# A change to a kernel

A Trainium2 kernel in Tile. Each change is traced through the code before it is run; then its result is given, and at the end why.

## The reference

~~~python
import math
import jax, jax.numpy as jnp
from jax import lax
import numpy as np
D_MODEL = 2048
BATCH = 1
SEQ = 512
DEPTH = 1
DEC_BATCH = 1
DEC_SEQ = 1024
PAST_LEN = 128
HEAD_DIM = 64
N_HEADS_A = 16
N_KV_HEADS_A = 4
GROUP_A = N_HEADS_A // N_KV_HEADS_A
WINDOW = 128
BLOCK = 128
N_HEADS_B = 8
D_A = N_HEADS_A * HEAD_DIM
D_KV_A = N_KV_HEADS_A * HEAD_DIM
D_B = N_HEADS_B * 2 * HEAD_DIM
D_MIX = D_A + D_B
SPLIT_WIDTHS = [D_A, D_KV_A, D_KV_A, D_A, D_B, D_B, D_B, D_B]
D_IN_PROJ = sum(SPLIT_WIDTHS)
SPLIT_POINTS = [int(c) for c in np.cumsum(SPLIT_WIDTHS)[:-1]]
NUM_BUCKETS = 32
MAX_DISTANCE = 128
EPS = 1e-6
kernel_name = "hymba_swa_sink_diffattn_t5bias_encoder"
def rms_norm(x, g):
    xf = x.astype(jnp.float32)
    y = xf * lax.rsqrt(jnp.mean(xf * xf, axis=-1, keepdims=True) + EPS)
    return (y * g.astype(jnp.float32)).astype(x.dtype)
def t5_bucket(rel):
    half = NUM_BUCKETS // 2
    max_exact = half // 2
    bucket = jnp.where(rel > 0, half, 0)
    n = jnp.abs(rel)
    nf = jnp.maximum(n, 1).astype(jnp.float32)
    large = max_exact + (jnp.log(nf / max_exact) / math.log(MAX_DISTANCE / max_exact)
                         * (half - max_exact)).astype(jnp.int32)
    large = jnp.minimum(large, half - 1)
    return bucket + jnp.where(n < max_exact, n, large)
def window_gqa(q, k, v, sink, rel_bias_a):
    B, S = q.shape[0], q.shape[1]
    nb = S // BLOCK
    qb = q.reshape(B, nb, BLOCK, N_KV_HEADS_A, GROUP_A, HEAD_DIM)
    pad = ((0, 0), (BLOCK, BLOCK), (0, 0), (0, 0))
    kp = jnp.pad(k, pad).reshape(B, nb + 2, BLOCK, N_KV_HEADS_A, HEAD_DIM)
    vp = jnp.pad(v, pad).reshape(B, nb + 2, BLOCK, N_KV_HEADS_A, HEAD_DIM)
    kb = jnp.concatenate([kp[:, :-2], kp[:, 1:-1], kp[:, 2:]], axis=2)
    vb = jnp.concatenate([vp[:, :-2], vp[:, 1:-1], vp[:, 2:]], axis=2)
    s = jnp.einsum('bnqhgd,bnkhd->bnhgqk', qb, kb).astype(jnp.float32) * (HEAD_DIM ** -0.5)
    qi = jnp.arange(BLOCK)[:, None]
    kj = jnp.arange(3 * BLOCK)[None, :]
    rel = kj - BLOCK - qi
    bias = rel_bias_a[t5_bucket(rel)].astype(jnp.float32)
    bias = bias.transpose(2, 0, 1).reshape(N_KV_HEADS_A, GROUP_A, BLOCK, 3 * BLOCK)
    kpos = jnp.arange(nb)[:, None] * BLOCK - BLOCK + kj
    valid = ((jnp.abs(rel) <= WINDOW)[None]
             & ((kpos >= 0) & (kpos < S))[:, None, :])
    s = jnp.where(valid[None, :, None, None], s + bias, -jnp.inf)
    sink_l = jnp.broadcast_to(sink.astype(jnp.float32).reshape(1, 1, N_KV_HEADS_A, GROUP_A, 1, 1),
                              s.shape[:-1] + (1,))
    p = jax.nn.softmax(jnp.concatenate([s, sink_l], axis=-1), axis=-1)[..., :-1]
    o = jnp.einsum('bnhgqk,bnkhd->bnqhgd', p.astype(v.dtype), vb)
    return o.reshape(B, S, D_A)
def diff_attention(q, k, v, lam, lam_init, subln_g, rel_bias_b):
    B, S = q.shape[0], q.shape[1]
    nb = S // BLOCK
    qb = q.reshape(B, nb, BLOCK, N_HEADS_B, 2, HEAD_DIM).transpose(1, 0, 2, 3, 4, 5)
    kpos = jnp.arange(S)
    scale = HEAD_DIM ** -0.5
    def one_block(args):
        qblk, n = args
        s = jnp.einsum('bqhcd,bkhcd->bhcqk', qblk, k).astype(jnp.float32) * scale
        qpos = n * BLOCK + jnp.arange(BLOCK)
        rel = kpos[None, :] - qpos[:, None]
        bias = rel_bias_b[t5_bucket(rel)].astype(jnp.float32).transpose(2, 0, 1)
        p = jax.nn.softmax(s + bias[None, :, None], axis=-1)
        pd = p[:, :, 0] - lam * p[:, :, 1]
        return jnp.einsum('bhqk,bkhe->bqhe', pd.astype(v.dtype), v)
    o = lax.map(one_block, (qb, jnp.arange(nb)))
    o = o.transpose(1, 0, 2, 3, 4).reshape(B, S, N_HEADS_B, 2 * HEAD_DIM)
    o = rms_norm(o, subln_g) * (1.0 - lam_init)
    return o.reshape(B, S, D_B)
def mixer_layer(x, layer_idx, norm_g, w_in, w_out, sink, lq1, lk1, lq2, lk2, subln_g, rel_bias):
    B, S, _ = x.shape
    h = rms_norm(x, norm_g) @ w_in
    qa, ka, va, ga, qb, kb, vb, gb = jnp.split(h, SPLIT_POINTS, axis=-1)
    oa = window_gqa(qa.reshape(B, S, N_HEADS_A, HEAD_DIM),
                    ka.reshape(B, S, N_KV_HEADS_A, HEAD_DIM),
                    va.reshape(B, S, N_KV_HEADS_A, HEAD_DIM),
                    sink, rel_bias[:, :N_HEADS_A])
    lam_init = 0.8 - 0.6 * math.exp(-0.3 * layer_idx)
    lam = (jnp.exp(jnp.sum(lq1.astype(jnp.float32) * lk1.astype(jnp.float32)))
           - jnp.exp(jnp.sum(lq2.astype(jnp.float32) * lk2.astype(jnp.float32))) + lam_init)
    ob = diff_attention(qb.reshape(B, S, N_HEADS_B, 2, HEAD_DIM),
                        kb.reshape(B, S, N_HEADS_B, 2, HEAD_DIM),
                        vb.reshape(B, S, N_HEADS_B, 2 * HEAD_DIM),
                        lam, lam_init, subln_g, rel_bias[:, N_HEADS_A:])
    mixed = jnp.concatenate([jax.nn.silu(ga) * oa, jax.nn.silu(gb) * ob], axis=-1)
    return x + mixed @ w_out
def encode(x, norm_g, w_in, w_out, sink, lambda_q1, lambda_k1, lambda_q2, lambda_k2, subln_g,
           rel_bias, final_g):
    for l in range(DEPTH):
        x = mixer_layer(x, l, norm_g[l], w_in[l], w_out[l], sink[l], lambda_q1[l], lambda_k1[l],
                        lambda_q2[l], lambda_k2[l], subln_g[l], rel_bias)
    return rms_norm(x, final_g)
def setup_inputs(seed: int = 0) -> dict:
    key = jax.random.key(seed)
    ks = jax.random.split(key, 13)
    f32 = jnp.float32
    return {
        "x_prompt": jax.random.normal(ks[0], (BATCH, SEQ, D_MODEL), f32),
        "x_sample": jax.random.normal(ks[1], (DEC_BATCH, DEC_SEQ, D_MODEL), f32),
        "norm_g": 1.0 + 0.05 * jax.random.normal(ks[2], (DEPTH, D_MODEL), f32),
        "w_in": jax.random.normal(ks[3], (DEPTH, D_MODEL, D_IN_PROJ), f32) * D_MODEL ** -0.5,
        "w_out": jax.random.normal(ks[4], (DEPTH, D_MIX, D_MODEL), f32) * D_MIX ** -0.5,
        "sink": 0.5 * jax.random.normal(ks[5], (DEPTH, N_HEADS_A), f32),
        "lambda_q1": 0.1 * jax.random.normal(ks[6], (DEPTH, HEAD_DIM), f32),
        "lambda_k1": 0.1 * jax.random.normal(ks[7], (DEPTH, HEAD_DIM), f32),
        "lambda_q2": 0.1 * jax.random.normal(ks[8], (DEPTH, HEAD_DIM), f32),
        "lambda_k2": 0.1 * jax.random.normal(ks[9], (DEPTH, HEAD_DIM), f32),
        "subln_g": 1.0 + 0.05 * jax.random.normal(ks[10], (DEPTH, 2 * HEAD_DIM), f32),
        "rel_bias": 0.1 * jax.random.normal(ks[11], (NUM_BUCKETS, N_HEADS_A + N_HEADS_B), f32),
        "final_g": 1.0 + 0.05 * jax.random.normal(ks[12], (D_MODEL,), f32),
    }
def reference(x_prompt, x_sample, norm_g, w_in, w_out, sink, lambda_q1, lambda_k1, lambda_q2,
              lambda_k2, subln_g, rel_bias, final_g):
    y_prompt = encode(x_prompt, norm_g, w_in, w_out, sink, lambda_q1, lambda_k1, lambda_q2,
                      lambda_k2, subln_g, rel_bias, final_g)
    y_sample = encode(x_sample, norm_g, w_in, w_out, sink, lambda_q1, lambda_k1, lambda_q2,
                      lambda_k2, subln_g, rel_bias, final_g)
    return (y_prompt, y_sample)
_drawn_inputs = setup_inputs
def setup_inputs(seed=0):
    import zlib
    import numpy as np
    out = dict(_drawn_inputs(seed))
    spreads = {}
    factors = {'sink': 8.0, 'lambda_q1': 6.483, 'lambda_k2': 8.0, 'subln_g': 3.083}
    for name, (base, spread) in spreads.items():
        noise = np.random.default_rng([zlib.crc32(name.encode()), seed]).standard_normal(out[name].shape)
        drawn = base * np.exp(spread * noise) if base else spread * noise
        out[name] = __import__('jax').numpy.asarray(drawn.astype(out[name].dtype))
    for name, factor in factors.items():
        out[name] = (out[name] * factor).astype(out[name].dtype)
    return out
~~~

## The kernel

This version passes the check below. Parts that the changes do not touch are left out, as marked.

~~~python
import math
from contextlib import ExitStack
import concourse.bass as bass
import concourse.tile as tile
from concourse import mybir
from concourse.masks import make_identity
from concourse._compat import with_exitstack
F32 = mybir.dt.float32
F32R = mybir.dt.float32r
AF = mybir.ActivationFunctionType
ALU = mybir.AluOpType
PSUM = bass.MemoryType.PSUM
DRAM = bass.MemoryType.DRAM
P = 128
DM = 2048
KT = DM // P
TC = 512
HB = 8
NKV = 4
GRP = 4
DH = 64
EPS = 1e-6
LAM_INIT = 0.8 - 0.6 * math.exp(-0.3 * 0)
MASKED = -1.0e30
C_QB, C_KB, C_QA, C_KA, C_GA, C_GB = 0, 8, 16, 24, 26, 34
N_FM = 42
LB = 2048
LA = 512
GAP_AS = 2.0
GAP_BS = 1.1
GAP_AP = 1.3
GAP_BP = 1.3
def raw(ap):
    return ap.bitcast(F32)
@with_exitstack
def kernel_body(
    ctx: ExitStack,
    tc: tile.TileContext,
    xt_p: bass.AP,
# ... lines 40 to 56 left out
):
    nc = tc.nc
    V, S, T = nc.vector, nc.scalar, nc.tensor
    dma = nc.sync.dma_start
    const = ctx.enter_context(tc.tile_pool(name="const", bufs=1))
    dram = ctx.enter_context(tc.tile_pool(name="dram", bufs=1, space=DRAM))
    ident = const.tile([P, P], F32, name="ident")
    make_identity(nc, ident)
    ones = const.tile([P, P], F32, name="ones")
    nc.gpsimd.memset(ones, 1.0)
    ones_r = const.tile([P, P], F32R, name="ones_r")
    V.tensor_copy(ones_r, ones)
    eps = const.tile([P, 1], F32, name="eps")
    nc.gpsimd.memset(eps, EPS)
    ng = const.tile([P, KT], F32, name="ng")
    dma(out=ng, in_=norm_g)
    fg = const.tile([P, KT], F32, name="fg")
    sg = const.tile([P, 1], F32, name="sg")
    nsink = const.tile([P, 4 * NKV], F32, name="nsink")
    lamv = const.tile([P, 2], F32, name="lamv")
    lsum = const.tile([P, 2], F32, name="lsum")
    def constants():
        dma(out=fg, in_=final_g)
        dma(out=sg, in_=subln_g)
        V.tensor_scalar(out=sg, in0=sg, scalar1=0.5 * (1.0 - LAM_INIT), scalar2=None, op0=ALU.mult)
        dma(out=nsink, in_=sink.to_broadcast([P, 4 * NKV]))
        V.tensor_scalar(out=nsink, in0=nsink, scalar1=-1.0, scalar2=None, op0=ALU.mult)
        nc.gpsimd.memset(lamv, 1.0)
        with tc.tile_pool(name="lam", bufs=1) as lp:
            lin = lp.tile([P, 4, DH], F32, name="lin")
            for n, src in enumerate((lq1, lk1, lq2, lk2)):
                dma(out=lin[:, n, :], in_=src.to_broadcast([P, DH]))
            lprod = lp.tile([P, DH], F32, name="lprod")
# ... lines 90 to 94 left out
        S.activation(out=lsum, in_=lsum, func=AF.Exp)
        V.tensor_tensor(out=lamv[:, 1:2], in0=lsum[:, 0:1], in1=lsum[:, 1:2], op=ALU.subtract)
        V.tensor_scalar(out=lamv[:, 1:2], in0=lamv[:, 1:2], scalar1=LAM_INIT, scalar2=None, op0=ALU.add)
    rep_a = [dram.tile([P, LA], F32, name=f"rep_a{h}") for h in range(16)]
    rep_b = [dram.tile([P, LB], F32, name=f"rep_b{h}") for h in range(HB)]
    def bias_rows(psp, pool):
        constants()
        yield
        rb = const.tile([33, 24], F32, name="rb")
        nc.gpsimd.memset(rb[32:33], MASKED)
        dma(out=rb[0:32], in_=rel_bias)
        row_a = dram.tile([16, LA], F32, name="row_a")
        row_b = dram.tile([HB, LB], F32, name="row_b")
        for n in range(1 + LB // TC):
            oh = pool.tile([P, TC], F32, name="xr")
            dma(out=oh[0:33], in_=oh_a if n == 0 else oh_b[:, (n - 1) * TC:n * TC])
            m, heads = (16, rb[:, 0:16]) if n == 0 else (HB, rb[:, 16:24])
            ps = psp.tile([P, 512], F32, name="pp")
            T.matmul(ps[0:m, :], lhsT=heads, rhs=oh[0:33], start=True, stop=True)
            o = ev.tile([P, TC], F32, name="o", bufs=2)
            V.tensor_copy(o[0:m], ps[0:m, :])
            dma(out=row_a if n == 0 else row_b[:, (n - 1) * TC:n * TC], in_=o[0:m])
            yield
        for h in range(16):
            dma(out=rep_a[h], in_=row_a[h:h + 1, :].to_broadcast([P, LA]))
            yield
        for h in range(HB):
            dma(out=rep_b[h], in_=row_b[h:h + 1, :].to_broadcast([P, LB]))
            yield
    def toeplitz(rep, length, start, width):
        flat = rep.rearrange("a b -> (a b)")[P - 1:P - 1 + P * (length - 1)]
        return flat.rearrange("(p l) -> p l", l=length - 1)[:, start - P + 1:start - P + 1 + width]
# ... lines 127 to 129 left out
    def make_batch(nm, xt, yt, ntok, normed):
        b = Record()
        b.nm, b.xt, b.yt, b.n, b.normed = nm, xt, yt, ntok, normed
        b.nch = ntok // TC
        b.nb = ntok // P
        b.fm = [dram.tile([P, ntok], F32, name=f"fm_{nm}{c}") for c in range(N_FM)]
        b.v = [dram.tile([ntok, 256], F32, name=f"v_{nm}{g}") for g in range(5)]
        b.rstd = [dram.tile([1, ntok], F32, name=f"rstd_{nm}{h}") for h in range(HB)]
        b.mix = [[dram.tile([P, TC], F32, name=f"mix_{nm}{c}_{k}") for k in range(KT)] for c in range(b.nch)]
        return b
    bs = make_batch("s", xt_s, yt_s, 1024, False)
    bp_ = make_batch("p", xt_p, yt_p, 512, True)
    act = ctx.enter_context(tc.tile_pool(name="act", bufs=KT))
    ev = ctx.enter_context(tc.tile_pool(name="ev", bufs=2))
    nrm = ctx.enter_context(tc.tile_pool(name="nrm", bufs=1))
    def sum_squares(acc, t, first):
        sq = ev.tile([P, TC], F32, name="sq", bufs=2)
        S.activation(out=acc if first else sq, in_=t, func=AF.Square)
        if not first:
            V.tensor_tensor(out=acc, in0=acc, in1=sq, op=ALU.add)
    def rsqrt_mean(dst, src, n):
        S.activation(out=dst, in_=src, func=AF.Sqrt, scale=1.0 / n, bias=eps)
        V.reciprocal(out=dst, in_=dst)
    def rstd_of(acc, psp):
        ps = psp.tile([P, 512], F32, name="pp")
        for t in range(TC // P):
            T.matmul(ps[:, t:t + 1], lhsT=acc[:, t * P:(t + 1) * P], rhs=ones[:, 0:1], start=True, stop=True)
        rc = nrm.tile([P, TC // P], F32, name="rc", bufs=3)
        rsqrt_mean(rc, ps[:, 0:TC // P], DM)
        ps = psp.tile([P, 512], F32, name="pp")
        for t in range(TC // P):
            T.matmul(ps[:, t * P:(t + 1) * P], lhsT=rc[:, t:t + 1].to_broadcast([P, P]), rhs=ident, start=True, stop=True)
        return rc, ps
    def norm_of(b, acc, psp, pool):
        rc, ps = rstd_of(acc, psp)
        rb = pool.tile([P, TC], F32, name="rb_", bufs=2)
        V.tensor_copy(rb, ps)
        b.norms.append((rc, rb))
    def fetch(b, c, k, pool):
        xr = pool.tile([P, TC], F32, name="xr")
        dma(out=xr, in_=b.xt[k * P:(k + 1) * P, c * TC:(c + 1) * TC])
        return xr
    def new_chunk():
        ch = Record()
        ch.hi, ch.lo = [], []
        return ch
    def split_x(ch, xr, k, pool, scale=None):
        hi = pool.tile([P, TC], F32R, name="hi")
        lo = pool.tile([P, TC], F32R, name="lo")
        if scale is None:
            S.copy(out=hi, in_=xr)
            V.tensor_tensor(out=lo, in0=xr, in1=raw(hi), op=ALU.subtract)
        else:
            S.activation(out=hi, in_=xr, func=AF.Copy, scale=scale)
            V.scalar_tensor_tensor(out=lo, in0=xr, scalar=scale, in1=raw(hi), op0=ALU.mult, op1=ALU.subtract)
        ch.hi.append(hi)
        ch.lo.append(lo)
    def load_mix(b, c, pool):
        ch = new_chunk()
        for k in range(KT):
            hi = pool.tile([P, TC], F32R, name="hi")
            lo = pool.tile([P, TC], F32R, name="lo")
            dma(out=raw(lo), in_=b.mix[c][k])
            S.copy(out=hi, in_=raw(lo))
            V.tensor_tensor(out=lo, in0=raw(lo), in1=raw(hi), op=ALU.subtract)
            ch.hi.append(hi)
            ch.lo.append(lo)
        return ch
    def weights(src, wp, before=None):
        a, c = src.shape[1], src.shape[2]
        wr = wp.tile([P, a, c], F32, name="wr")
        dma(out=wr, in_=src)
        if before:
            before()
        wh = wp.tile([P, a, c], F32R, name="wh")
        S.copy(out=wh, in_=wr)
        wl = wp.tile([P, a, c], F32R, name="wl")
        V.tensor_tensor(out=wl, in0=wr, in1=raw(wh), op=ALU.subtract)
        return wh, wl
    def project(chs, w, psp, wp):
        ps = [psp.tile([P, 512], F32, name="pp") for _ in chs]
        for part in range(4):
            wh, wl = weights(w[:, 4 * part:4 * part + 4, :], wp)
            for j in range(4):
                k = 4 * part + j
                for n, ch in enumerate(chs):
                    T.matmul(ps[n], lhsT=wh[:, j, :], rhs=ch.hi[k], start=(k == 0), stop=False)
                    T.matmul(ps[n], lhsT=wh[:, j, :], rhs=ch.lo[k], start=False, stop=False)
                for n, ch in enumerate(chs):
                    T.matmul(ps[n], lhsT=wl[:, j, :], rhs=ch.hi[k], start=False, stop=(k == KT - 1))
                yield len(chs) * 3 * 0.216
        return ps
    def in_fm(b, chs, c, psp, wp):
        ps = yield from project(chs, w_fm[c], psp, wp)
        gate = c >= C_GA
        f = 0.125 if c < C_KB or C_QA <= c < C_KA else 1.0
        for n, ch in enumerate(chs):
            o = ev.tile([P, TC], F32, name="o", bufs=2)
            h = ps[n]
            if not b.normed:
                V.scalar_tensor_tensor(out=o, in0=h, scalar=f, in1=b.norms[n][1], op0=ALU.mult, op1=ALU.mult)
                h = o
            elif not gate:
                S.activation(out=o, in_=h, func=AF.Copy, scale=f)
            if gate:
                th = ev.tile([P, TC], F32, name="sq", bufs=2)
                S.activation(out=th, in_=h, func=AF.Tanh, scale=0.5)
                V.scalar_tensor_tensor(out=o, in0=th, scalar=1.0, in1=h, op0=ALU.add, op1=ALU.mult)
            dma(out=b.fm[c][:, n * TC:(n + 1) * TC], in_=o)
        done.add((b.nm, "fm", c))
    def in_v(b, chs, g, psp, wp, before=None):
        ps = [[psp.tile([P, 2, 256], F32, name="pp") for _ in range(2)] for _ in chs]
        for part in range(8):
            wh, wl = weights(w_v[g][:, 2 * part:2 * part + 2, :], wp, before and (lambda: before(g, part)))
            for j in range(2):
                k = 2 * part + j
                for n, ch in enumerate(chs):
                    for t in range(4):
# ... lines 248 to 253 left out
                        T.matmul(o, lhsT=ch.lo[k][:, tok], rhs=wh[:, j, :], start=False, stop=(k == KT - 1),
                                 skip_group_check=True)
                yield len(chs) * 12 * 0.109
        if before:
            before(g, 8)
        for n, ch in enumerate(chs):
            for t in range(4):
                o = ev.tile([P, 256], F32, name="ov", bufs=2)
                f = 1.0 if b.normed else b.norms[n][0][:, t:t + 1]
                S.activation(out=o, in_=ps[n][t // 2][:, t % 2, :], func=AF.Copy, scale=f)
                dma(out=b.v[g][n * TC + t * P:n * TC + (t + 1) * P, :], in_=o)
        done.add((b.nm, "v", g))
    def in_v_all(b, chs, psp, wp, before=None):
        for g in range(5):
            yield from in_v(b, chs, g, psp, wp, before)
    def in_fm_all(b, chs, psp, wp):
        order = []
        for pr in range(2):
            order += [C_KA + pr] + [C_QA + 4 * pr + j for j in range(4)] + [C_GA + 4 * pr + j for j in range(4)]
        for h in range(HB):
            order += [C_KB + h, C_QB + h, C_GB + h]
        for c in order:
            yield from in_fm(b, chs, c, psp, wp)
    def out_proj(b, c, ch, psp, wp, yp):
        y = yp.tile([P, KT, TC], F32, name="y")
        acc = yp.tile([P, TC], F32, name="acc")
        for d in range(KT):
            xr = yp.tile([P, TC], F32, name="xr", bufs=2)
            dma(out=xr, in_=b.xt[d * P:(d + 1) * P, c * TC:(c + 1) * TC])
            ps = yield from project([ch], w_o[d], psp, wp)
            V.tensor_tensor(out=y[:, d, :], in0=ps[0], in1=xr, op=ALU.add)
            sum_squares(acc, y[:, d, :], d == 0)
        _, r = rstd_of(acc, psp)
        for d in range(KT):
            V.scalar_tensor_tensor(out=y[:, d, :], in0=y[:, d, :], scalar=fg[:, d:d + 1], in1=r, op0=ALU.mult, op1=ALU.mult)
            if d % 2 == 1:
                rows = slice((d - 1) * P, (d + 1) * P)
                dma(out=b.yt[rows, c * TC:(c + 1) * TC].rearrange("(d p) t -> p d t", p=P), in_=y[:, d - 1:d + 1, :])
        yield 1.3
    def need(*keys):
        for k in keys:
            while k not in done:
                yield None
    def load_qk(at, tagname, src, n, bufs=2):
        lo = at.tile([P, n], F32R, name=f"{tagname}_lo", bufs=bufs)
        dma(out=raw(lo)[0:DH], in_=src)
        dma(out=raw(lo)[DH:P], in_=src)
        hi = at.tile([P, n], F32R, name=f"{tagname}_hi", bufs=bufs)
        S.copy(out=hi, in_=raw(lo))
        return hi, lo
    def attention_a(b, at, gap, pss, pst, pso, psp):
        n, nb = b.n, b.nb
        def load_head(kv):
            lo_rows = slice(DH, P) if kv % 2 == 0 else slice(0, DH)
            rows = slice(0, DH) if kv % 2 == 0 else slice(DH, P)
            k_hi, k_lo = load_qk(at, "k", b.fm[C_KA + kv // 2][(kv % 2) * DH:(kv % 2 + 1) * DH, :], n, 1)
            V.tensor_tensor(out=k_lo, in0=raw(k_lo), in1=raw(k_hi), op=ALU.subtract)
            vv = at.tile([P, nb, P], F32R, name="vv")
            dma(out=raw(vv)[:, :, lo_rows], in_=b.v[0][:, kv * DH:(kv + 1) * DH].rearrange("(j p) d -> p j d", p=P))
            S.copy(out=vv[:, :, rows], in_=raw(vv)[:, :, lo_rows])
            V.tensor_tensor(out=vv[:, :, lo_rows], in0=raw(vv)[:, :, lo_rows], in1=raw(vv)[:, :, rows], op=ALU.subtract)
            bias = at.tile([P, GRP, 384], F32, name="bias")
            for g in range(GRP):
                dma(out=bias[:, g, :], in_=toeplitz(rep_a[kv * GRP + g], LA, 127, 384))
            return k_hi, k_lo, vv, bias
        def load_q(kv, i):
            q_lo = at.tile([P, GRP, P], F32R, name="q_lo")
            q_hi = at.tile([P, GRP, P], F32R, name="q_hi", bufs=2)
# ... lines 322 to 328 left out
        def scores(u):
            kv, i, gp = u.at
            k_hi, k_lo, _, bias = u.head
            u.k0 = max(i - 1, 0)
            u.nk = (min(i + 1, nb - 1) - u.k0 + 1) * P
            nk, keys = u.nk, slice(u.k0 * P, u.k0 * P + u.nk)
            b0 = (u.k0 - i + 1) * P
            ns = nsink[:, kv * GRP + 2 * gp:kv * GRP + 2 * gp + 2]
            nm = at.tile([P, 2], F32, name="nm", bufs=3)
            z = at.tile([P, 2], F32, name="z", bufs=3)
            t = u.t = at.tile([P, 2, 384], F32, name="t", bufs=3)
            s = pss.tile([P, 2, 512], F32, name="s")
            for g in range(2):
                qt = u.q[:, 2 * gp + g, :]
                T.matmul(s[:, g, 0:nk], lhsT=qt, rhs=k_hi[:, keys], start=True, stop=False)
                T.matmul(s[:, g, 0:nk], lhsT=qt, rhs=k_lo[:, keys], start=False, stop=True)
            for g in range(2):
                V.tensor_tensor_reduce(
                    out=t[:, g, 0:nk], in0=s[:, g, 0:nk], in1=bias[:, 2 * gp + g, b0:b0 + nk], scale=-1.0,
                    scalar=ns[:, g:g + 1], op0=ALU.add, op1=ALU.min, accum_out=nm[:, g:g + 1],
                )
                S.activation(out=t[:, g, 0:nk], in_=t[:, g, 0:nk], func=AF.Exp, scale=-1.0,
                             bias=nm[:, g:g + 1], accum_out=z[:, g:g + 1])
            V.tensor_tensor(out=nm, in0=nm, in1=ns, op=ALU.subtract)
            S.activation(out=nm, in_=nm, func=AF.Exp)
            V.tensor_tensor(out=z, in0=z, in1=nm, op=ALU.add)
            V.reciprocal(out=z, in_=z)
            for g in range(2):
                V.tensor_scalar(out=t[:, g, 0:nk], in0=t[:, g, 0:nk], scalar1=z[:, g:g + 1], scalar2=None, op0=ALU.mult)
        def turn(u, j0, j1):
            if j0 == 0:
                u.ph = at.tile([P, 3, 2, P], F32R, name="ph", bufs=2)
                u.pl = at.tile([P, 3, 2, P], F32R, name="pl", bufs=2)
            tp = pst.tile([P, 2, 2, P], F32, name="tp")
            for j in range(j0, j1):
                for g in range(2):
                    T.transpose(out=tp[:, j - j0, g, :], in_=u.t[:, g, j * P:(j + 1) * P], identity=ident)
            tp = tp[:, 0:j1 - j0]
            S.copy(out=u.ph[:, j0:j1], in_=tp)
            V.tensor_tensor(out=u.pl[:, j0:j1], in0=tp, in1=raw(u.ph)[:, j0:j1], op=ALU.subtract)
        def values(u):
            kv, i, gp = u.at
            vv = u.head[2]
            lo_rows = slice(DH, P) if kv % 2 == 0 else slice(0, DH)
            rows = slice(0, DH) if kv % 2 == 0 else slice(DH, P)
            gr = (kv // 2) * GRP + 2 * gp
            o = pso.tile([P, 512], F32, name="o_ps")[:, 0:256]
            for j in range(u.nk // P):
                T.matmul(o, lhsT=vv[:, u.k0 + j, :], rhs=u.ph[:, j].rearrange("p g q -> p (g q)"), start=(j == 0), stop=False)
                T.matmul(o, lhsT=vv[:, u.k0 + j, :], rhs=u.pl[:, j].rearrange("p g q -> p (g q)"), start=False,
                         stop=(j == u.nk // P - 1))
            gt = at.tile([P, 256], F32, name="gt", bufs=2)
            for g in range(2):
                dma(out=gt[rows, g * P:(g + 1) * P], in_=b.fm[C_GA + gr + g][rows, i * P:(i + 1) * P])
            oa = at.tile([P, 256], F32, name="oa", bufs=2)
            S.copy(out=oa[rows], in_=o[lo_rows])
            V.tensor_tensor(out=oa[rows], in0=o[rows], in1=oa[rows], op=ALU.add)
            V.scalar_tensor_tensor(out=oa[rows], in0=oa[rows], scalar=0.5, in1=gt[rows], op0=ALU.mult, op1=ALU.mult)
            c, ii = i // (TC // P), i % (TC // P)
            for g in range(2):
                dma(out=b.mix[c][gr + g][rows, ii * P:(ii + 1) * P], in_=oa[rows, g * P:(g + 1) * P])
        def finish(u):
            turn(u, 0, 2)
            yield gap
            if u.nk > 2 * P:
                turn(u, 2, 3)
                yield gap
            values(u)
            yield gap
        yield from need((b.nm, "v", 0))
        prev = None
        for kv in range(NKV):
            gr = (kv // 2) * GRP
            yield from need((b.nm, "fm", C_KA + kv // 2), *((b.nm, "fm", C_QA + 2 * kv + j) for j in range(2)),
                            *((b.nm, "fm", C_GA + gr + g) for g in range(GRP)))
            loaded = load_head(kv)
            for i in range(nb):
                q = load_q(kv, i)
                for gp in range(2):
                    u = Record()
                    u.at, u.head, u.q = (kv, i, gp), loaded, q
                    scores(u)
                    yield gap
                    if prev:
                        yield from finish(prev)
                    prev = u
        yield from finish(prev)
        done.add((b.nm, "a"))
    def attention_b(b, at, gap, pss, pst, pso, psp):
        n, nb = b.n, b.nb
        nq = nb // 4
        sw = n + (nb - 1) * P
        def load_head(h):
            hd = Record()
            hd.h = h
            hd.strip = at.tile([P, sw], F32, name="strip", bufs=2)
            dma(out=hd.strip, in_=toeplitz(rep_b[h], LB, 1023 - (nb - 1) * P, sw))
            hd.ks = []
            for m in range(2):
                k_hi, k_lo = load_qk(at, "k", b.fm[C_KB + h][m * DH:(m + 1) * DH, :], n)
                V.tensor_tensor(out=k_lo, in0=raw(k_lo), in1=raw(k_hi), op=ALU.subtract)
                hd.ks.append((k_hi, k_lo))
            vg, vo = 1 + h // 2, (h % 2) * P
            hd.v_lo = at.tile([P, nb, P], F32R, name="v_lo", bufs=2)
            dma(out=raw(hd.v_lo), in_=b.v[vg][:, vo:vo + P].rearrange("(j p) d -> p j d", p=P))
            hd.v_hi = at.tile([P, nb, P], F32R, name="v_hi", bufs=2)
            S.copy(out=hd.v_hi, in_=raw(hd.v_lo))
            V.tensor_tensor(out=hd.v_lo, in0=raw(hd.v_lo), in1=raw(hd.v_hi), op=ALU.subtract)
            hd.osb = at.tile([P, n], F32, name="osb")
            return hd
        def load_q(hd, c):
            hd.qs = []
            for m in range(2):
# ... lines 442 to 445 left out
        def scores(u, m):
            if m == 0:
                u.nm = at.tile([P, 2], F32, name="nm", bufs=3)
                u.z = at.tile([P, 2], F32, name="z", bufs=3)
# ... lines 450 to 452 left out
            s = pss.tile([P, n], F32, name="s")
# ... lines 454 to 458 left out
            t = at.tile([P, n], F32, name="t", bufs=4)
# ... lines 460 to 471 left out
        def turn(u, kq):
            qi = u.i % 2
            if qi == 0:
                u.pair.pts.append((at.tile([P, 4, 2, P], F32R, name="ph", bufs=3), at.tile([P, 4, 2, P], F32R, name="pl", bufs=3)))
            tp = pst.tile([P, 4, P], F32, name="tp")
            for j in range(4):
                kk = kq * 4 + j
                T.transpose(out=tp[:, j, :], in_=u.p[0][:, kk * P:(kk + 1) * P], identity=ident)
            ph, pl = u.pair.pts[kq]
            S.copy(out=ph[:, :, qi, :], in_=tp)
            V.tensor_tensor(out=pl[:, :, qi, :], in0=tp, in1=raw(ph)[:, :, qi, :], op=ALU.subtract)
        def values(pr, part):
            c, odd = pr.i0 // 4, (pr.i0 // 2) % 2
            if part == 0 and odd == 0:
                pr.head.o = pso.tile([P, 512], F32, name="o_ps")
            oo = pr.head.o[:, odd * 256:(odd + 1) * 256]
            per = nb // 4
            for kk in range(part * per, (part + 1) * per):
                ph, pl = (x[:, kk % 4, :, :].rearrange("p a q -> p (a q)") for x in pr.pts[kk // 4])
                T.matmul(oo, lhsT=pr.head.v_hi[:, kk, :], rhs=ph, start=(kk == 0), stop=False)
                T.matmul(oo, lhsT=pr.head.v_hi[:, kk, :], rhs=pl, start=False, stop=False)
                T.matmul(oo, lhsT=pr.head.v_lo[:, kk, :], rhs=ph, start=False, stop=(kk == nb - 1))
            if part == 3 and odd == 1:
                S.copy(out=pr.head.osb[:, c * TC:(c + 1) * TC], in_=pr.head.o)
                if c == b.nch - 1:
                    post.append([6, pr.head])
        def normalise(hd):
            h = hd.h
            ssq = psp.tile([P, 512], F32, name="pp")
            for c in range(b.nch):
                sq = at.tile([P, TC], F32, name="osq")
# ... lines 503 to 506 left out
            rc = at.tile([P, nb], F32, name="rc", bufs=2)
            rsqrt_mean(rc, ssq[:, 0:nb], P)
            dma(out=b.rstd[h].rearrange("a (i p) -> p (a i)", p=P), in_=rc)
            for c in range(b.nch):
                sl = slice(c * TC, (c + 1) * TC)
                r = at.tile([P, TC], F32, name="r")
                dma(out=r, in_=b.rstd[h][:, sl].to_broadcast([P, TC]))
                gt = at.tile([P, TC], F32, name="gt")
# ... lines 515 to 519 left out
        def slot():
            for x in post:
                x[0] -= 1
            while post and post[0][0] <= 0:
                normalise(post.pop(0)[1])
            return gap
        prev, pair, ready = None, None, []
# ... lines 527 to 550 left out
        for m in range(nq):
            turn(prev, m)
            yield slot()
        ready += [(prev.pair, part) for part in range(4)]
        for x in ready:
            values(*x)
            yield slot()
        while post:
            yield slot()
        done.add((b.nm, "b"))
    def attention(b, which, gap, *banks):
        with tc.tile_pool(name=f"at_{b.nm}", bufs=1, side="right", reuse_waits="tile") as at:
            yield from which(b, at, gap, *banks)
    def drive(main, side):
        owed = 0.0
        live = [main, side]
        stuck = [False, False]
        while any(live):
            n = 0 if live[0] and (owed > 0 or not live[1]) else 1
            if live[1 - n] and (not live[n] or stuck[n]):
                n = 1 - n
            assert not stuck[n] or not stuck[1 - n]
            try:
                c = next(live[n])
            except StopIteration:
                live[n] = None
                stuck = [False, False]
                continue
            if c is None:
                stuck[n] = True
            else:
                stuck[1 - n] = False
                owed = owed + c if n else max(owed - c, -1.0)
    def run(g):
        for _ in g:
            pass
    ps_pool = lambda name, bufs: tc.tile_pool(name=name, bufs=bufs, space=PSUM, reuse_waits="tile")
    w_pool = lambda name, bufs: tc.tile_pool(name=name, bufs=bufs, reuse_waits="tile")
    with tc.tile_pool(name="act2", bufs=KT, side="right", reuse_waits="tile") as act2, w_pool("wp1", 2) as wp:
        with tc.tile_pool(name="xraw1", bufs=8, side="right", reuse_waits="tile") as xraw, ps_pool("psv", 8) as psp:
            chs = [new_chunk(), new_chunk()]
            accs = [xraw.tile([P, TC], F32, name="acc", bufs=2) for _ in chs]
            bs.norms = []
            bias = bias_rows(psp, xraw)
            def before(g, part):
                if g > 0:
                    next(bias, None)
                    return
                if part == 8:
                    for n in range(2):
                        norm_of(bs, accs[n], psp, nrm)
                    return
                for k in (2 * part, 2 * part + 1):
                    for n in range(2):
                        xr = fetch(bs, n, k, xraw)
                        split_x(chs[n], xr, k, (act, act2)[n], ng[:, k:k + 1])
                        sum_squares(accs[n], xr, k == 0)
            run(in_v_all(bs, chs, psp, wp, before))
            run(bias)
        with ps_pool("psp1", 4) as psp, ps_pool("pss1", 1) as pss, ps_pool("pst1", 1) as pst, ps_pool("pso1", 1) as pso, \
                ExitStack() as held:
            bp_.norms = []
            raws = []
            def side():
                yield from attention(bs, attention_a, GAP_AS, pss, pst, pso, psp)
                xraw = held.enter_context(tc.tile_pool(name="xraw2", bufs=KT, side="right", reuse_waits="tile"))
                acc = xraw.tile([P, TC], F32, name="acc", bufs=1)
                for k in range(KT):
                    raws.append(fetch(bp_, 0, k, xraw))
                    sum_squares(acc, raws[k], k == 0)
                    yield 1.0
                norm_of(bp_, acc, psp, xraw)
                for k in range(KT):
                    V.scalar_tensor_tensor(out=raws[k], in0=raws[k], scalar=ng[:, k:k + 1], in1=bp_.norms[0][1],
                                           op0=ALU.mult, op1=ALU.mult)
                    yield 1.0
            drive(in_fm_all(bs, chs, psp, wp), side())
            ch_p = new_chunk()
            for k in range(KT):
                split_x(ch_p, raws[k], k, act)
    with w_pool("wp2", 3) as wp, ps_pool("psp2", 2) as psp, ps_pool("pss2", 2) as pss, ps_pool("pst2", 1) as pst, \
            ps_pool("pso2", 1) as pso:
        def main():
            yield from in_v_all(bp_, [ch_p], psp, wp)
            yield from in_fm_all(bp_, [ch_p], psp, wp)
            yield from need(("s", "a"), ("s", "b"))
            with tc.tile_pool(name="yp", bufs=1, reuse_waits="tile") as yp:
                for c in range(2):
                    ch = load_mix(bs, c, act)
                    yield from out_proj(bs, c, ch, psp, wp, yp)
                yield from need(("p", "a"), ("p", "b"))
                with tc.tile_pool(name="act3", bufs=KT, side="right", reuse_waits="tile") as act3:
                    ch = load_mix(bp_, 0, act3)
                    yield from out_proj(bp_, 0, ch, psp, wp, yp)
        def side():
            yield from attention(bs, attention_b, GAP_BS, pss, pst, pso, psp)
            yield from attention(bp_, attention_a, GAP_AP, pss, pst, pso, psp)
            yield from attention(bp_, attention_b, GAP_BP, pss, pst, pso, psp)
        drive(main(), side())
_OUTS = [(2048, 512), (2048, 1024)]
def _buckets(rel):
    import numpy as np
    n = np.abs(rel)
    large = 8 + sum((n >= t).astype(np.int64) for t in (12, 16, 23, 32, 46, 64, 91))
    return np.where(rel > 0, 16, 0) + np.where(n < 8, n, large)
# ... lines 656 to 660 left out
    rows = np.arange(33)[:, None]
# ... lines 662 to 698 left out
def kernel(**inputs):
# ... lines 700 to 706 left out
    for name, v in _layout(inputs).items():
        v = _np.ascontiguousarray(v)
        arrays[f"in_{name}_dram"] = v
        args.append(nc.dram_tensor(f"in_{name}_dram", v.shape, _mybir.dt.from_np(v.dtype), kind="ExternalInput").ap())
    for i, shape in enumerate(_OUTS):
        args.append(nc.dram_tensor(f"out_{i}_dram", shape, F32, kind="ExternalOutput").ap())
# ... lines 713 to 717 left out
~~~

## The check

Each version is built for the chip and then run in the instruction-level simulator with its race detector on. The run must end, and the outputs must be finite and agree with the reference within bounds. A version can fail by a data race, a semaphore race, a deadlock, NaN or inf, wrong values, a read of memory that it has not written, or a refusal by the build. The simulator fills memory that was never written with NaN and refuses most reads of bytes that still belong to an earlier tile. Tile gives a tile its slot at its first write; tiles of one tag take their slots in the order in which the code first writes them, while other ready work may be reordered; a deadlock over slots is found when the kernel is built.

## Change 1, to the kernel above

~~~diff
--- before.py
+++ after.py
@@ -26,9 +26,11 @@
 N_FM = 42
 LB = 2048
 LA = 512
-GAP_AS = 2.0
-GAP_BS = 1.1
-GAP_AP = 1.3
+LATE = 4
+WR = [3]
+GAP_AS = 2.1
+GAP_BS = 1.05
+GAP_AP = 1.7
 GAP_BP = 1.3
 def raw(ap):
     return ap.bitcast(F32)
@@ -142,29 +144,34 @@
     act = ctx.enter_context(tc.tile_pool(name="act", bufs=KT))
     ev = ctx.enter_context(tc.tile_pool(name="ev", bufs=2))
     nrm = ctx.enter_context(tc.tile_pool(name="nrm", bufs=1))
+    def square(t, pool):
+        sq = pool.tile([P, TC], F32, name="sq")
+        S.activation(out=sq, in_=t, func=AF.Square)
+        return sq
     def sum_squares(acc, t, first):
-        sq = ev.tile([P, TC], F32, name="sq", bufs=2)
-        S.activation(out=acc if first else sq, in_=t, func=AF.Square)
-        if not first:
-            V.tensor_tensor(out=acc, in0=acc, in1=sq, op=ALU.add)
+        if first:
+            S.activation(out=acc, in_=t, func=AF.Square)
+        else:
+            V.tensor_tensor(out=acc, in0=acc, in1=square(t, ev), op=ALU.add)
     def rsqrt_mean(dst, src, n):
         S.activation(out=dst, in_=src, func=AF.Sqrt, scale=1.0 / n, bias=eps)
         V.reciprocal(out=dst, in_=dst)
-    def rstd_of(acc, psp):
+    def rstd_cols(acc, psp):
         ps = psp.tile([P, 512], F32, name="pp")
         for t in range(TC // P):
             T.matmul(ps[:, t:t + 1], lhsT=acc[:, t * P:(t + 1) * P], rhs=ones[:, 0:1], start=True, stop=True)
         rc = nrm.tile([P, TC // P], F32, name="rc", bufs=3)
         rsqrt_mean(rc, ps[:, 0:TC // P], DM)
+        return rc
+    def rstd_rows(rc, psp, pool=None, **kw):
         ps = psp.tile([P, 512], F32, name="pp")
         for t in range(TC // P):
             T.matmul(ps[:, t * P:(t + 1) * P], lhsT=rc[:, t:t + 1].to_broadcast([P, P]), rhs=ident, start=True, stop=True)
-        return rc, ps
-    def norm_of(b, acc, psp, pool):
-        rc, ps = rstd_of(acc, psp)
-        rb = pool.tile([P, TC], F32, name="rb_", bufs=2)
+        if pool is None:
+            return ps
+        rb = pool.tile([P, TC], F32, name="rb", **kw)
         V.tensor_copy(rb, ps)
-        b.norms.append((rc, rb))
+        return rb
     def fetch(b, c, k, pool):
         xr = pool.tile([P, TC], F32, name="xr")
         dma(out=xr, in_=b.xt[k * P:(k + 1) * P, c * TC:(c + 1) * TC])
@@ -186,6 +193,7 @@
         ch.lo.append(lo)
     def load_mix(b, c, pool):
         ch = new_chunk()
+        yield ch
         for k in range(KT):
             hi = pool.tile([P, TC], F32R, name="hi")
             lo = pool.tile([P, TC], F32R, name="lo")
@@ -194,10 +202,10 @@
             V.tensor_tensor(out=lo, in0=raw(lo), in1=raw(hi), op=ALU.subtract)
             ch.hi.append(hi)
             ch.lo.append(lo)
-        return ch
+            yield
     def weights(src, wp, before=None):
         a, c = src.shape[1], src.shape[2]
-        wr = wp.tile([P, a, c], F32, name="wr")
+        wr = wp.tile([P, a, c], F32, name="wr", bufs=WR[0])
         dma(out=wr, in_=src)
         if before:
             before()
@@ -206,9 +214,11 @@
         wl = wp.tile([P, a, c], F32R, name="wl")
         V.tensor_tensor(out=wl, in0=wr, in1=raw(wh), op=ALU.subtract)
         return wh, wl
-    def project(chs, w, psp, wp):
+    def project(chs, w, psp, wp, along=iter(()), ahead=iter(())):
         ps = [psp.tile([P, 512], F32, name="pp") for _ in chs]
         for part in range(4):
+            for _ in range(4):
+                next(ahead, None)
             wh, wl = weights(w[:, 4 * part:4 * part + 4, :], wp)
             for j in range(4):
                 k = 4 * part + j
@@ -217,6 +227,8 @@
                     T.matmul(ps[n], lhsT=wh[:, j, :], rhs=ch.lo[k], start=False, stop=False)
                 for n, ch in enumerate(chs):
                     T.matmul(ps[n], lhsT=wl[:, j, :], rhs=ch.hi[k], start=False, stop=(k == KT - 1))
+                if k >= 4 and k % 2 == 0:
+                    next(along, None)
                 yield len(chs) * 3 * 0.216
         return ps
     def in_fm(b, chs, c, psp, wp):
@@ -227,7 +239,7 @@
             o = ev.tile([P, TC], F32, name="o", bufs=2)
             h = ps[n]
             if not b.normed:
-                V.scalar_tensor_tensor(out=o, in0=h, scalar=f, in1=b.norms[n][1], op0=ALU.mult, op1=ALU.mult)
+                V.scalar_tensor_tensor(out=o, in0=h, scalar=f, in1=b.rb[n], op0=ALU.mult, op1=ALU.mult)
                 h = o
             elif not gate:
                 S.activation(out=o, in_=h, func=AF.Copy, scale=f)
@@ -259,7 +271,7 @@
         for n, ch in enumerate(chs):
             for t in range(4):
                 o = ev.tile([P, 256], F32, name="ov", bufs=2)
-                f = 1.0 if b.normed else b.norms[n][0][:, t:t + 1]
+                f = 1.0 if b.normed else b.rc[n][:, t:t + 1]
                 S.activation(out=o, in_=ps[n][t // 2][:, t % 2, :], func=AF.Copy, scale=f)
                 dma(out=b.v[g][n * TC + t * P:n * TC + (t + 1) * P, :], in_=o)
         done.add((b.nm, "v", g))
@@ -274,22 +286,26 @@
             order += [C_KB + h, C_QB + h, C_GB + h]
         for c in order:
             yield from in_fm(b, chs, c, psp, wp)
-    def out_proj(b, c, ch, psp, wp, yp):
-        y = yp.tile([P, KT, TC], F32, name="y")
-        acc = yp.tile([P, TC], F32, name="acc")
+    def out_proj(b, c, mix, psp, wp, yp, before):
+        y = []
+        ch = next(mix)
+        acc = yp.tile([P, TC], F32, name="acc", bufs=1)
         for d in range(KT):
             xr = yp.tile([P, TC], F32, name="xr", bufs=2)
             dma(out=xr, in_=b.xt[d * P:(d + 1) * P, c * TC:(c + 1) * TC])
-            ps = yield from project([ch], w_o[d], psp, wp)
-            V.tensor_tensor(out=y[:, d, :], in0=ps[0], in1=xr, op=ALU.add)
-            sum_squares(acc, y[:, d, :], d == 0)
-        _, r = rstd_of(acc, psp)
-        for d in range(KT):
-            V.scalar_tensor_tensor(out=y[:, d, :], in0=y[:, d, :], scalar=fg[:, d:d + 1], in1=r, op0=ALU.mult, op1=ALU.mult)
-            if d % 2 == 1:
-                rows = slice((d - 1) * P, (d + 1) * P)
-                dma(out=b.yt[rows, c * TC:(c + 1) * TC].rearrange("(d p) t -> p d t", p=P), in_=y[:, d - 1:d + 1, :])
-        yield 1.3
+            ps = yield from project([ch], w_o[d], psp, wp, before, mix)
+            y.append(yp.tile([P, TC], F32, name="y", bufs=KT))
+            V.tensor_tensor(out=y[d], in0=ps[0], in1=xr, op=ALU.add)
+            sum_squares(acc, y[d], d == 0)
+        def finish(spread):
+            rc = rstd_cols(acc, psp)
+            yield
+            r = rstd_rows(rc, psp, nrm if spread else None, bufs=2)
+            for d in range(KT):
+                yield
+                V.scalar_tensor_tensor(out=y[d], in0=y[d], scalar=fg[:, d:d + 1], in1=r, op0=ALU.mult, op1=ALU.mult)
+                dma(out=b.yt[d * P:(d + 1) * P, c * TC:(c + 1) * TC], in_=y[d])
+        return finish
     def need(*keys):
         for k in keys:
             while k not in done:
@@ -337,14 +353,13 @@
             nm = at.tile([P, 2], F32, name="nm", bufs=3)
             z = at.tile([P, 2], F32, name="z", bufs=3)
             t = u.t = at.tile([P, 2, 384], F32, name="t", bufs=3)
-            s = pss.tile([P, 2, 512], F32, name="s")
             for g in range(2):
+                s = pss.tile([P, 512], F32, name="s")
                 qt = u.q[:, 2 * gp + g, :]
-                T.matmul(s[:, g, 0:nk], lhsT=qt, rhs=k_hi[:, keys], start=True, stop=False)
-                T.matmul(s[:, g, 0:nk], lhsT=qt, rhs=k_lo[:, keys], start=False, stop=True)
-            for g in range(2):
+                T.matmul(s[:, 0:nk], lhsT=qt, rhs=k_hi[:, keys], start=True, stop=False)
+                T.matmul(s[:, 0:nk], lhsT=qt, rhs=k_lo[:, keys], start=False, stop=True)
                 V.tensor_tensor_reduce(
-                    out=t[:, g, 0:nk], in0=s[:, g, 0:nk], in1=bias[:, 2 * gp + g, b0:b0 + nk], scale=-1.0,
+                    out=t[:, g, 0:nk], in0=s[:, 0:nk], in1=bias[:, 2 * gp + g, b0:b0 + nk], scale=-1.0,
                     scalar=ns[:, g:g + 1], op0=ALU.add, op1=ALU.min, accum_out=nm[:, g:g + 1],
                 )
                 S.activation(out=t[:, g, 0:nk], in_=t[:, g, 0:nk], func=AF.Exp, scale=-1.0,
@@ -387,16 +402,18 @@
             c, ii = i // (TC // P), i % (TC // P)
             for g in range(2):
                 dma(out=b.mix[c][gr + g][rows, ii * P:(ii + 1) * P], in_=oa[rows, g * P:(g + 1) * P])
-        def finish(u):
-            turn(u, 0, 2)
-            yield gap
-            if u.nk > 2 * P:
-                turn(u, 2, 3)
+        def follow(prev, last):
+            if last:
+                values(last)
                 yield gap
-            values(u)
-            yield gap
+            if prev:
+                turn(prev, 0, 2)
+                yield gap
+                if prev.nk > 2 * P:
+                    turn(prev, 2, 3)
+                    yield gap
         yield from need((b.nm, "v", 0))
-        prev = None
+        prev = last = None
         for kv in range(NKV):
             gr = (kv // 2) * GRP
             yield from need((b.nm, "fm", C_KA + kv // 2), *((b.nm, "fm", C_QA + 2 * kv + j) for j in range(2)),
@@ -409,10 +426,10 @@
                     u.at, u.head, u.q = (kv, i, gp), loaded, q
                     scores(u)
                     yield gap
-                    if prev:
-                        yield from finish(prev)
-                    prev = u
-        yield from finish(prev)
+                    yield from follow(prev, last)
+                    prev, last = u, prev
+        yield from follow(prev, last)
+        yield from follow(None, prev)
         done.add((b.nm, "a"))
     def attention_b(b, at, gap, pss, pst, pso, psp):
         n, nb = b.n, b.nb
@@ -421,7 +438,7 @@
         def load_head(h):
             hd = Record()
             hd.h = h
-            hd.strip = at.tile([P, sw], F32, name="strip", bufs=2)
+            hd.strip = at.tile([P, sw], F32, name="strip", bufs=b.nch)
             dma(out=hd.strip, in_=toeplitz(rep_b[h], LB, 1023 - (nb - 1) * P, sw))
             hd.ks = []
             for m in range(2):
@@ -558,9 +575,11 @@
         while post:
             yield slot()
         done.add((b.nm, "b"))
-    def attention(b, which, gap, *banks):
-        with tc.tile_pool(name=f"at_{b.nm}", bufs=1, side="right", reuse_waits="tile") as at:
-            yield from which(b, at, gap, *banks)
+    ps_pool = lambda name, bufs, side="right": tc.tile_pool(name=name, bufs=bufs, side=side, space=PSUM, reuse_waits="tile")
+    def attention(b, which, gap, s_bufs, t_bufs, psp):
+        with tc.tile_pool(name=f"at_{b.nm}", bufs=1, side="right", reuse_waits="tile") as at, \
+                ps_pool(f"pss_{b.nm}", s_bufs) as pss, ps_pool(f"pst_{b.nm}", t_bufs) as pst, ps_pool(f"pso_{b.nm}", 1) as pso:
+            yield from which(b, at, gap, pss, pst, pso, psp)
     def drive(main, side):
         owed = 0.0
         live = [main, side]
@@ -584,68 +603,72 @@
     def run(g):
         for _ in g:
             pass
-    ps_pool = lambda name, bufs: tc.tile_pool(name=name, bufs=bufs, space=PSUM, reuse_waits="tile")
     w_pool = lambda name, bufs: tc.tile_pool(name=name, bufs=bufs, reuse_waits="tile")
     with tc.tile_pool(name="act2", bufs=KT, side="right", reuse_waits="tile") as act2, w_pool("wp1", 2) as wp:
-        with tc.tile_pool(name="xraw1", bufs=8, side="right", reuse_waits="tile") as xraw, ps_pool("psv", 8) as psp:
+        with tc.tile_pool(name="xraw1", bufs=9, side="right", reuse_waits="tile") as xraw, ps_pool("psv", 8, "left") as psp:
             chs = [new_chunk(), new_chunk()]
             accs = [xraw.tile([P, TC], F32, name="acc", bufs=2) for _ in chs]
-            bs.norms = []
             bias = bias_rows(psp, xraw)
+            squares = []
             def before(g, part):
                 if g > 0:
                     next(bias, None)
                     return
+                late = squares if part == 8 else squares[:-LATE]
+                del squares[:len(late)]
+                for n, sq in late:
+                    V.tensor_tensor(out=accs[n], in0=accs[n], in1=sq, op=ALU.add)
                 if part == 8:
-                    for n in range(2):
-                        norm_of(bs, accs[n], psp, nrm)
+                    bs.rc = [rstd_cols(acc, psp) for acc in accs]
                     return
                 for k in (2 * part, 2 * part + 1):
                     for n in range(2):
                         xr = fetch(bs, n, k, xraw)
                         split_x(chs[n], xr, k, (act, act2)[n], ng[:, k:k + 1])
-                        sum_squares(accs[n], xr, k == 0)
+                        if k == 0:
+                            sum_squares(accs[n], xr, True)
+                        else:
+                            squares.append((n, square(xr, xraw)))
             run(in_v_all(bs, chs, psp, wp, before))
             run(bias)
-        with ps_pool("psp1", 4) as psp, ps_pool("pss1", 1) as pss, ps_pool("pst1", 1) as pst, ps_pool("pso1", 1) as pso, \
-                ExitStack() as held:
-            bp_.norms = []
+            bs.rb = [rstd_rows(rc, psp, nrm, bufs=2) for rc in bs.rc]
+        with ps_pool("psp1", 4, "left") as psp, ExitStack() as held:
             raws = []
             def side():
-                yield from attention(bs, attention_a, GAP_AS, pss, pst, pso, psp)
+                yield from attention(bs, attention_a, GAP_AS, 2, 1, psp)
                 xraw = held.enter_context(tc.tile_pool(name="xraw2", bufs=KT, side="right", reuse_waits="tile"))
                 acc = xraw.tile([P, TC], F32, name="acc", bufs=1)
                 for k in range(KT):
                     raws.append(fetch(bp_, 0, k, xraw))
                     sum_squares(acc, raws[k], k == 0)
                     yield 1.0
-                norm_of(bp_, acc, psp, xraw)
+                rb = rstd_rows(rstd_cols(acc, psp), psp, xraw, bufs=1)
                 for k in range(KT):
-                    V.scalar_tensor_tensor(out=raws[k], in0=raws[k], scalar=ng[:, k:k + 1], in1=bp_.norms[0][1],
+                    V.scalar_tensor_tensor(out=raws[k], in0=raws[k], scalar=ng[:, k:k + 1], in1=rb,
                                            op0=ALU.mult, op1=ALU.mult)
                     yield 1.0
             drive(in_fm_all(bs, chs, psp, wp), side())
             ch_p = new_chunk()
             for k in range(KT):
                 split_x(ch_p, raws[k], k, act)
-    with w_pool("wp2", 3) as wp, ps_pool("psp2", 2) as psp, ps_pool("pss2", 2) as pss, ps_pool("pst2", 1) as pst, \
-            ps_pool("pso2", 1) as pso:
+    WR[0] = 4
+    with w_pool("wp2", 3) as wp, ps_pool("psp2", 2, "left") as psp:
         def main():
             yield from in_v_all(bp_, [ch_p], psp, wp)
             yield from in_fm_all(bp_, [ch_p], psp, wp)
             yield from need(("s", "a"), ("s", "b"))
             with tc.tile_pool(name="yp", bufs=1, reuse_waits="tile") as yp:
+                left = iter(())
                 for c in range(2):
-                    ch = load_mix(bs, c, act)
-                    yield from out_proj(bs, c, ch, psp, wp, yp)
+                    left = (yield from out_proj(bs, c, load_mix(bs, c, act), psp, wp, yp, left))(True)
                 yield from need(("p", "a"), ("p", "b"))
                 with tc.tile_pool(name="act3", bufs=KT, side="right", reuse_waits="tile") as act3:
-                    ch = load_mix(bp_, 0, act3)
-                    yield from out_proj(bp_, 0, ch, psp, wp, yp)
+                    mix = load_mix(bp_, 0, act3)
+                    run((yield from out_proj(bp_, 0, mix, psp, wp, yp, left))(False))
         def side():
-            yield from attention(bs, attention_b, GAP_BS, pss, pst, pso, psp)
-            yield from attention(bp_, attention_a, GAP_AP, pss, pst, pso, psp)
-            yield from attention(bp_, attention_b, GAP_BP, pss, pst, pso, psp)
+            yield from attention(bs, attention_b, GAP_BS, 2, 1, psp)
+            yield from attention(bp_, attention_a, GAP_AP, 3, 2, psp)
+            yield from attention(bp_, attention_b, GAP_BP, 3, 2, psp)
         drive(main(), side())
 _OUTS = [(2048, 512), (2048, 1024)]
 def _buckets(rel):
~~~

### Trace

1. The diff in order.
   - Constants: `LATE = 4`, `WR = [3]`, new gaps.
   - `square` and `sum_squares`: tag `sq` comes from a passed pool.
   - `rstd_of` is split into `rstd_cols` and `rstd_rows`, and `norm_of` goes. Tag `rb_` becomes `rb`.
   - `load_mix` becomes a generator. `wr` gets `WR[0]` slots.
   - `project` steps two side generators, `along` and `ahead`.
   - `in_fm` and `in_v` read `b.rb` and `b.rc`.
   - `out_proj`: `y` is 16 tiles instead of one, with a deferred `finish`.
   - `attention_a`: one score bank per `g`, and `values` runs one unit later.
   - `strip` gets `b.nch` slots. PSUM pools for attention open inside `attention`.
   - Phase 1: `xraw1` has 9 slots and squares are queued in a list. `WR[0] = 4` before phase 2.

2. PSUM banks. Phase 1 `psv` has 8 banks. `in_v` holds 4, and `rstd_cols` at part 8 takes two more. Next, `psp1` 4 + `pss` 2×1 + `pst` 1 + `pso` 1 = 8. In phase 2 with batch s, `s` is [P, 1024] fp32, 2 banks, so 2 + 4 + 1 + 1 = 8. With batch p: 2 + 3 + 2 + 1 = 8. Each total meets the 8 banks exactly.

3. SBUF with `act2` and `at_s` both open, in bytes.
   - const: about 1952
   - act and act2: 131072
   - ev: sq 4096 + o 4096 + ov 2048 = 10240
   - nrm: 4192
   - wp1: 3×2048 + 4×2048 = 14336
   - at_s: k 8192, vv 4096, bias 6144, q 6144, nm and z 192, t 9216, ph and pl 12288, gt and oa 4096 = 50368

   The sum is 212160 against about 212,800 (about 208 KiB), so it fits with about 650 to spare. Part of `load_q` is left out, so an unseen tile there cannot be counted.

4. Other SBUF places. In phase 1, `xraw1` holds 9 `xr`, 9 `sq` and 2 `acc`, or 40 KiB. With 128 + 10 + 4 + 14 + 2 and the small `lam` pool it reaches about 200 KiB. With `act3` and `yp` open: 1952 + 65536 + 10240 + 4192 + 20480 + 38912 + 65536 = 206848, or 202 KiB. `at_s` under `attention_b` grows only by 2 KiB of `wr`; its full total includes unseen lines.

5. `attention_a`: can the delayed `values` deadlock on `vv`, which has one slot? At a head change `load_head(kv+1)` is written before the two old units' `values`. The new `vv` waits for those reads. Old `values` need old `ph`/`pl` (two slots) and `o_ps`. The new `scores` need `k`, `bias`, `t`, `q`, `s`, `nm` and `z`, whose old users do not need the new `vv`. With u1 new, `follow(prev, last)` values one old unit and turns the other; with u2 it values the other before u1 is turned. The first need of the new `vv` is `values(u1)`, after both. No cycle. `t` has 3 slots for at most u and prev, plus one free.

6. Tail of `attention_a`: after the loop prev = U(N), last = U(N-1). `follow(prev, last)` values N-1 and turns N, then `follow(None, prev)` values N. Every unit gets its `values` before `done.add`.

7. `project` and `load_mix`: `ch = next(mix)` yields the empty record. Part 0 steps `ahead` four times before k = 0..3 are read, so `ch.hi[0..3]` exist. Part 3 fills 12..15. From d = 1 the generator is exhausted and `next(ahead, None)` is harmless. Closed by `for _ in range(4): next(ahead, None)`.

8. `finish` for chunk 0 runs inside chunk 1. Each `project` steps `along` at k = 4, 6, ..., 14, six times. Step 1 reads old `acc` through `rstd_cols`, and step 2 builds `r`. Steps 3 to 6 of d = 0 write out y[0..3]. The new `acc` and y[0] come after that project, so the single `acc` slot and 16 `y` slots free in code order. PSUM needs the project bank and one more, of two. `r` is copied to `nrm` tag `rb`, whose earlier `bs.rb` tiles have no reader by then. The last call uses `spread` False and keeps `r` in its bank. All closed.

9. `bs.rc` is made at `before(0, 8)`, ahead of the `ov` loop reading `b.rc[n]`. `bs.rb` is made after `run(bias)` and before `in_fm`. For batch p `normed` is True and neither is read.

10. The queue of squares in `before`, g = 0, each entry `(n, sq)`.
    - Part 0: k = 0 goes straight to `accs`, k = 1 appends 2. Length 2.
    - Part 1: `squares[:-4]` is empty, four appended. Length 6.
    - Part 2: the slice takes 2, which are deleted from `squares` and added. 4 left, then 8.
    - Parts 3 to 7: 4 taken, 4 left, 8 after the appends. At most 8 of 9 `sq` slots are live.

    After part 7 the 8 entries are k = 12..15 for both chunks.

11. Part 8: are those 8 added? `late = squares if part == 8 else squares[:-LATE]` binds the list itself here, where the other parts bind a copy. `del squares[:len(late)]` is then `del squares[:8]` on that same list, so `late` is empty too. `for n, sq in late:` runs zero times. No `V.tensor_tensor` adds k = 12..15, and `bs.rc = [rstd_cols(acc, psp) ...]` follows at once.

12. Effect: `accs[n]` holds 12 of 16 row tiles, 1536 of 2048 features, but `rsqrt_mean(rc, ..., DM)` still divides by 2048. The mean square is about 0.75 of the true one, so `rc` is about 1.155 times too large. It scales `v` through `b.rc` and q, k and gates through `b.rb`. Scores in both attentions grow by about 4/3, and gates and `v` by 15 per cent. The final RMS norm covers x plus the mixed term, so this does not cancel. The sub-layer norm cancels only the `v` scale of branch B.

13. Does it fail otherwise first? The unread `sq` tiles are written and merely unread, and all values stay finite. The smaller sum is still positive, so Sqrt and reciprocal give no NaN.

14. Weighing: the lost squares occur on every schedule, because the Python trace drops them. The space total in step 3 is close but fits as counted. The forecast is a finished run with finite but wrong `y_sample`, since the hi/lo splitting in the code aims at far finer agreement than errors of several per cent.

Verdict before the run: it gives wrong values (chance of passing: 3 in 100).

### Result

The version gave wrong values.

~~~text
output 0 (1, 512, 2048): relative error 5.026e-06 (under 2e-2 is asked for); farthest at (0, 419, 247): -0.37051549553871155 for -0.3704792857170105
output 1 (1, 1024, 2048): relative error 2.280e-01 (under 2e-2 is asked for); farthest at (0, 171, 135): 1.6631419658660889 for 0.1846005767583847
~~~

## Trying a fix

Step 11 found the fault: at part 8 `late` is the list `squares` itself, so the `del` empties both. Output 1, `y_sample`, is the output built from `accs`, and its relative error of 2.280e-01 fits step 12's shortfall; output 0 at 5.026e-06 never reads them. The repair needs `late` to be a copy at part 8 too.

~~~diff
--- before.py
+++ after.py
@@ -615,5 +615,5 @@
                     next(bias, None)
                     return
-                late = squares if part == 8 else squares[:-LATE]
+                late = squares[:] if part == 8 else squares[:-LATE]
                 del squares[:len(late)]
                 for n, sq in late:
~~~

With a copy, the `del` clears only the queue and the loop adds the eight entries for k = 12 to 15 before `rstd_cols` reads `accs`, so all 2048 features count. No tile or slot is added: eight of nine `sq` slots are live and their readers come at part 8. The failing run already completed on the same pools, and output 0 agreed closely. The remaining risk is a smaller error in output 1 hidden by the large one. Chance of passing: 96 in 100.

The patched version passed the check.

The run confirms that both outputs agree once the last eight squares are added; it gives no new error figures, and the patched version was not run on a chip. The patch cures the fault: the program now has adds that it lacked. It gives up nothing of the change, as the delay by `LATE` stays. Moving the `del` line below the loop that adds would serve as well.

## Why change 1 failed

The deciding rule is Python's, from the code alone: a plain assignment gives a list a second name, while a slice makes a new list, so a `del` through one name shows through the other only where both names stand for one list. The adds are missing from the traced program, so a chip would compute the same wrong numbers. The kernel before the change added each square at once in `sum_squares` and kept no list.

The trace in hindsight. The forecast was right. Step 11 decided it, on the queue counts of step 10, and step 14 names `y_sample`, which the message confirms. Step 3 left the unprinted part of `load_q` open; the first run was built and reached its outputs, which settles that space, and the slots of steps 5 and 8 raised no refusal or deadlock. The patched version passed on the same pools.

To carry over. When a change queues work in a Python list and drains it with `del`, check on each branch whether the drained name is a copy or the list itself, and count the entries the final flush really handles.
